# A change to a kernel

A Trainium2 kernel in raw Bass. Each change is traced through the code before it is run; then its result is given, and at the end why.

## The inputs

From the reference program:

~~~python
D_MODEL = 1024
BATCH = 1
SEQ = 256
DEPTH = 2
N_A_LAYERS = DEPTH // 2
N_B_LAYERS = DEPTH - N_A_LAYERS
N_DENSE = (DEPTH + 1) // 2
N_MOE = DEPTH // 2
HGRN_HEADS = 8
HGRN_HEAD_DIM = D_MODEL // HGRN_HEADS
HGRN_CHUNK = 64
NSA_HEADS = 16
NSA_KV_HEADS = 4
NSA_HPG = NSA_HEADS // NSA_KV_HEADS
NSA_HEAD_DIM = D_MODEL // NSA_HEADS
N_BRANCH = 3
CMP_BLOCK = 32
CMP_STRIDE = 16
CMP_HIDDEN = 256
SLC_BLOCK = 64
SLC_TOP = 16
WINDOW = 512
Q_BLOCK = 128
REL_BUCKETS = 32
REL_MAX_DIST = 2048
FFN_DIM = 2816
N_EXPERTS = 8
TOP_K = 2
EXPERT_DIM = 3584
NORM_EPS = 1e-6
NEG_INF = -1e30
FORCE_BONUS = 1e4
kernel_name = "hybrid_hgrn2_nsa_yoco_moe"
_drawn_inputs = setup_inputs
def setup_inputs(seed: int = 0) -> dict:
    key = jax.random.key(seed)
    ks = jax.random.split(key, 32)
    f32 = jnp.float32
    H, dh, G = NSA_HEADS, NSA_HEAD_DIM, NSA_KV_HEADS
    def nrm(k, shape, fan_in):
        return jax.random.normal(k, shape, f32) * fan_in ** -0.5
    def gain(k, shape):
        return 1.0 + 0.02 * jax.random.normal(k, shape, f32)
    return {
        'x': jax.random.normal(ks[0], (BATCH, SEQ, D_MODEL), f32),
        'norm_mix_g': gain(ks[1], (DEPTH, D_MODEL)),
        'norm_ffn_g': gain(ks[2], (DEPTH, D_MODEL)),
        'a_w_in': nrm(ks[3], (N_A_LAYERS, D_MODEL, 4 * D_MODEL), D_MODEL),
        'a_w_out': nrm(ks[4], (N_A_LAYERS, D_MODEL, D_MODEL), D_MODEL),
        'a_onorm_g': gain(ks[5], (N_A_LAYERS, HGRN_HEAD_DIM)),
        'lb_param': 0.1 * jax.random.normal(ks[6], (DEPTH, D_MODEL), f32),
        'kv_norm_g': gain(ks[7], (D_MODEL,)),
        'w_kv': nrm(ks[8], (D_MODEL, N_BRANCH * 2 * G * dh), D_MODEL),
        'k_norm_g': gain(ks[9], (N_BRANCH, dh)),
        'cmp_pos_k': 0.02 * jax.random.normal(ks[10], (CMP_BLOCK, dh), f32),
        'cmp_w1_k': nrm(ks[11], (CMP_BLOCK * dh, CMP_HIDDEN), CMP_BLOCK * dh),
        'cmp_w2_k': nrm(ks[12], (CMP_HIDDEN, dh), CMP_HIDDEN),
        'cmp_pos_v': 0.02 * jax.random.normal(ks[13], (CMP_BLOCK, dh), f32),
        'cmp_w1_v': nrm(ks[14], (CMP_BLOCK * dh, CMP_HIDDEN), CMP_BLOCK * dh),
        'cmp_w2_v': nrm(ks[15], (CMP_HIDDEN, dh), CMP_HIDDEN),
        'b_w_in': nrm(ks[16], (N_B_LAYERS, D_MODEL, H * dh + N_BRANCH * H), D_MODEL),
        'b_w_out': nrm(ks[17], (N_B_LAYERS, H * dh, D_MODEL), H * dh),
        'b_qnorm_g': gain(ks[18], (N_B_LAYERS, dh)),
        'rel_bias': 0.2 * jax.random.normal(ks[19], (REL_BUCKETS, H), f32),
        'ffn_w_gu': nrm(ks[20], (N_DENSE, D_MODEL, 2 * FFN_DIM), D_MODEL),
        'ffn_w_down': nrm(ks[21], (N_DENSE, FFN_DIM, D_MODEL), FFN_DIM),
        'moe_router': nrm(ks[22], (N_MOE, D_MODEL, N_EXPERTS), D_MODEL),
        'moe_w_gu': nrm(ks[23], (N_MOE, N_EXPERTS, D_MODEL, 2 * EXPERT_DIM), D_MODEL),
        'moe_w_down': nrm(ks[24], (N_MOE, N_EXPERTS, EXPERT_DIM, D_MODEL), EXPERT_DIM),
    }
def setup_inputs(seed=0):
    import zlib
    import numpy as np
    out = dict(_drawn_inputs(seed))
    spreads = {}
    factors = {'kv_norm_g': 5.87,
     'k_norm_g': 4.062,
     'cmp_pos_k': 22.76,
     'cmp_pos_v': 35.645,
     'b_qnorm_g': 3.703}
    for name, (base, spread) in spreads.items():
        noise = np.random.default_rng([zlib.crc32(name.encode()), seed]).standard_normal(out[name].shape)
        drawn = base * np.exp(spread * noise) if base else spread * noise
        out[name] = __import__('jax').numpy.asarray(drawn.astype(out[name].dtype))
    for name, factor in factors.items():
        out[name] = (out[name] * factor).astype(out[name].dtype)
    return out
~~~

## The kernel

This version passes the check below. Parts that the changes do not touch are left out, as marked.

~~~python
import math
from contextlib import ExitStack
import numpy as np
import concourse.bass as bass
from concourse import mybir
F32 = mybir.dt.float32
F32R = mybir.dt.float32r
I32 = mybir.dt.int32
U32 = mybir.dt.uint32
ALU = mybir.AluOpType
ACT = mybir.ActivationFunctionType
AX = mybir.AxisListType
P = 128
D = 1024
KC = D // P
T = 256
TT = T // P
BANKS = 8
RING, SLOT = 6, 2048
PAIRS = 3
HEADS_A = 8
CH = 32
NCH = T // CH
PER_TILE = NCH // TT
MID = CH // 2 - 1
FFN = 2816
# ... lines 27 to 29 left out
CMP, STRIDE, HID = 32, 16, 256
# ... lines 31 to 35 left out
E, ED = 8, 3584
EK = ED // P
TILE = 96
TURNS = -(-T // TILE)
ITEMS = 16
assert E + 2 * T // TILE < ITEMS and TURNS == 3
GROUPS = TILE // 32
WIDE = 1792
# ... lines 44 to 46 left out
PIECE = D // 4
# ... lines 48 to 52 left out
ITEM = tile_chunks("gate", 0) + tile_chunks("up", 0) + tile_chunks("gate", 1) + tile_chunks("dn", 0, range(KC // 2))
# ... lines 54 to 67 left out
def constants():
# ... lines 69 to 76 left out
    c["slots"] = np.tile(np.arange(TILE)[None, :], (P, 1))
# ... lines 78 to 84 left out
def layout(c):
    at, out = 0, {}
# ... lines 87 to 97 left out
ROW_O, ROW_Q, ROW_K, ROW_POS = 7 * KC, 7 * KC + 1, 7 * KC + 2, 7 * KC + 5
# ... lines 99 to 105 left out
    def job(name, bank=None, among=range(BANKS)):
# ... lines 107 to 124 left out
        for tt in range(TT):
# ... lines 126 to 131 left out
    for tt in range(TT):
# ... lines 133 to 163 left out
    for tt in ORDER:
# ... lines 165 to 193 left out
def stream_table():
# ... lines 195 to 204 left out
    raw, pair, slots, pairs = {}, {}, [0] * RING, [0] * PAIRS
# ... lines 206 to 213 left out
def trunk(nc, ins, out):
    J, JBASE, JTURN, JPER = job_table()
    HALVES, RAW, RAW_BASE, PAIR, PAIR_BASE = stream_table()
    CPOS, CWIDTH = layout(constants())
    ctx = ExitStack()
    with ctx:
        def sb(name, shape, dt=F32):
            return ctx.enter_context(nc.sbuf_tensor(name, shape, dt))
        def sem(name):
            return ctx.enter_context(nc.semaphore(name))
# ... lines 224 to 235 left out
        hT = sb("hT", [P, KC, T])
        xn = sb("xn", [P, KC, T])
# ... lines 238 to 252 left out
        ps = ctx.enter_context(nc.psum_tensor("ps", [P, BANKS, 512], F32))
# ... lines 254 to 256 left out
        def K(name):
            at, n = CPOS[name]
            return const[:, at:at + n]
        def area(at, *shape, parts=P):
            n = int(np.prod(shape))
            assert at + n <= AR, (at, n)
            v = arena[0:parts, at:at + n]
            if len(shape) == 1:
                return v
            letters = "abcd"[:len(shape)]
            return v.rearrange(f"p ({' '.join(letters)}) -> p {' '.join(letters)}",
                               **{x: s for x, s in zip(letters[1:], shape[1:])})
# ... lines 269 to 288 left out
        def state(g, a):
            if STATE_AT[g, a] is None:
                return xn[:, 2 * g - 2:2 * g, :].rearrange("p a t -> p (a t)").rearrange("p (h e) -> p h e", e=P)
# ... lines 292 to 297 left out
        OT = xn
# ... lines 299 to 312 left out
        GB = xn[:, KC - 1, :]
# ... lines 314 to 325 left out
        acc = area(2048, TT, D)
        x_rows, item_x = area(0, TT, D), area(8000, GROUPS, PIECE)
        squares = area(4096, 4, 512)
        tok_ssq, tok_rstd, tok_part = area(11122, 2, TT), area(11126, TT), area(11128, TT)
        XT = area(8768, GROUPS, KC, 32)
        SU = area(4096, GROUPS, QUARTER)
# ... lines 332 to 337 stand in the diff
        first_row, second_row = area(7472, E), area(7480, E)
        spare = area(7500, 1)
        row_f = area(7488, TT, 2)
        row_at = area(7492, TT, 2).bitcast(U32)
        third_row, row_turn = area(7512, E), area(7520, TT, E)
        row_gap, row_later = area(7504, TT, 1), area(7506, TT, 1)
# ... lines 344 to 348 left out
        tw = area(10116, TT, 3)
        oh = area(10122, TT, 2, E)
        mask, pos = area(10154, TT, E), area(10186, TT, E)
        cnt = area(10202, E)
# ... lines 353 to 358 left out
        bank_free = [sem(f"bank_free{b}") for b in range(BANKS)]
# ... lines 360 to 373 left out
        act_step, dve_step, pool_step = sem("act_step"), sem("dve_step"), sem("pool_step")
# ... lines 375 to 385 left out
        gelu_ready, sq_b, rs_b, norm_b, gates_ready = [sem(n) for n in ("gelu_ready", "sq_b", "rs_b", "norm_b", "gates_ready")]
        pc_shift, pc_exp, pc_ready = sem("pc_shift"), sem("pc_exp"), sem("pc_ready")
        row_max, exp_done, weight_ready, p_ready, pv_done = [sem(n) for n in ("row_max", "exp_done", "weight_ready", "p_ready", "pv_done")]
        top_diff, top_exp, top_sig, mask_ready = sem("top_diff"), sem("top_exp"), sem("top_sig"), sem("mask_ready")
        router_scaled, tok_squared, tok_rstd_ready = sem("router_scaled"), sem("tok_squared"), sem("tok_rstd_ready")
# ... lines 391 to 396 stand in the diff
        stored = sem("stored")
        def free_bank(eng, job):
            b, k = J[job]
            if k:
                eng.wait_ge(bank_free[b], k)
# ... lines 402 to 423 left out
        def make_hi(eng, name):
# ... lines 425 to 428 left out
            eng.activation(w_hi[:, m, :], src, ACT.Copy).then_inc(hi_ready[m], 1)
        def make_lo(eng, name):
            m, k = PAIR[name]
            eng.wait_ge(hi_ready[m], k + 1)
            eng.tensor_tensor(w_lo[:, m, :], ring[:, RAW[name][0], :], w_hi[:, m, :].bitcast(F32), ALU.subtract).then_inc(lo_ready[m], 1)
        def columns(part):
            return slice(part * 2048 // PARTS, (part + 1) * 2048 // PARTS)
# ... lines 436 to 484 left out
        def bank_count(name, i):
            b, k = JTURN[name]
            return b, JBASE[b] + k + i * JPER[b]
# ... lines 488 to 496 left out
        def _(sp):
# ... lines 498 to 512 left out
            def small_loads():
                def row_load(at, src):
                    sp.dma_start(rows[at:at + src.shape[0], 0:src.shape[1]], src).then_inc(rows_loaded, 16)
# ... lines 516 to 520 left out
                for half in range(2):
                    for at, src in ((ROW_Q, ins["b_qnorm_g"]), (ROW_K, ins["k_norm_g"])):
                        n = src.shape[0]
                        sp.dma_start(rows[at:at + n, DH * half:DH * half + DH], src).then_inc(rows_loaded, 16)
# ... lines 525 to 533 left out
            for n, name in enumerate(HALVES):
# ... lines 535 to 547 left out
                elif kind in ("ga", "up"):
                    at = (FFN if kind == "up" else 0) + 256 * c
                    sp.dma_start(by_cols, columns(gu, at, 256)).then_inc(slot_ready[s], 16)
                elif kind == "dn":
                    sp.dma_start(by_rows, down[256 * c:256 * c + 256, :].rearrange("(k p) n -> p k n", p=P)).then_inc(slot_ready[s], 16)
                elif kind in ("kv0", "k", "v"):
                    at = 512 * c + (256 if kind == "v" else 0) if kind != "kv0" else 256 * c
                    sp.dma_start(by_cols, columns(kv, at, 256)).then_inc(slot_ready[s], 16)
# ... lines 556 to 563 left out
            for n in range(E + 2 * T // TILE):
                sp.dma_start(item_rows.ap()[n], hT[0:TILE, 0:KC // 2, :].rearrange("p c t -> p (c t)")).then_inc(rows_set, 16)
            e_gu, e_down = ins["moe_w_gu"][0], ins["moe_w_down"][0]
            def load_item(i, e, slot_free):
                w_gu = e_gu[bass.ds(e, 1)].rearrange("o (p k) n -> p (o k) n", p=P)
                w_dn = e_down[bass.ds(e, 1)].rearrange("o (j p r) d -> p (o j) (r d)", j=TILES, p=P)
                for m, (kind, j, q) in enumerate(ITEM):
# ... lines 571 to 574 left out
                    else:
                        at = (ED if kind == "up" else 0) + WIDE * j
                        sp.dma_start(v, w_gu[:, q, at:at + WIDE]).then_inc(ready, 16)
# ... lines 578 to 592 left out
            n_items = sp.value_load(route[0:1, ITEMS:ITEMS + 1], min_val=E, max_val=ITEMS - 1)
# ... lines 594 to 597 left out
            for tt in range(TT):
                sp.wait_ge(combined, tt + 1)
                sp.dma_start(out[0, P * tt:P * tt + P, :], acc[:, tt, :]).then_inc(stored, 16)
            sp.wait_ge(stored, 16 * TT)
        @block.gpsimd
        def _(pool):
# ... lines 604 to 607 left out
            for b in range(4):
# ... lines 609 to 611 left out
                pool.tensor_scalar(v, v, -1.0, 1.0, ALU.mult, ALU.add).then_inc(k_ready, 1)
# ... lines 613 to 619 left out
            def add_squares(s):
                pool.wait_ge(squared, 4 * s)
                pool.tensor_tensor(xn[:, 0:4, :], xn[:, 0:4, :], xn[:, 4:8, :], ALU.add).then_inc(pool_added, 1)
                pool.wait_ge(pool_added, s)
                pool.tensor_tensor(xn[:, 0:2, :], xn[:, 0:2, :], xn[:, 2:4, :], ALU.add).then_inc(squares_added, 1)
# ... lines 625 to 630 left out
            pool.tensor_tensor(w_router[:, :, :], w_router[:, :, :], moe_gain.unsqueeze(2).to_broadcast([P, KC, E]), ALU.mult).then_inc(router_scaled, 1)
            pool.wait_ge(router_scaled, 1)
            mix_gain = cols[:, ROW_MIX + KC:ROW_MIX + 2 * KC]
            pool.tensor_tensor(w_gate[:, :, :], w_gate[:, :, :], mix_gain.unsqueeze(2).to_broadcast([P, KC, 3 * HB]), ALU.mult).then_inc(gate_folded, 1)
# ... lines 635 to 637 left out
            pool.dma_start(scratch.ap().rearrange("p h x -> h p x"),
                           biasrow[:, 0:row].unsqueeze(1).to_broadcast([HB, COPIES, row])).then_inc(rows_out, 16)
# ... lines 640 to 668 left out
            steps = [0]
            def link(ins_):
                steps[0] += 1
                ins_.then_inc(pool_step, 1)
                pool.wait_ge(pool_step, steps[0])
# ... lines 674 to 676 left out
            for tt in range(TT):
                pool.tensor_scalar(x_rows[:, tt, :], acc[:, tt, :], tok_rstd[:, tt:tt + 1], None, ALU.mult).then_inc(x_rows_ready, 1)
# ... lines 679 to 715 left out
            link(pool.tensor_tensor(earlier, earlier, row_gap, ALU.subtract))
            link(pool.tensor_tensor(later, later, row_gap, ALU.add))
            pool.tensor_copy(row_at, row_f).then_inc(row_index, 1)
            everything = item_rows.ap().rearrange("i p d -> (i p) d")
            pool.wait_ge(x_rows_ready, TT)
            pool.wait_ge(rows_set, 16 * (E + 2 * T // TILE))
            pool.wait_ge(row_index, 1)
# ... lines 723 to 727 left out
            link(pool.tensor_tensor(tw_gap, tw[:, :, 2:3], tw[:, :, 1:2], ALU.subtract))
            link(pool.tensor_tensor(tw_gap, tw_gap, row_later, ALU.mult))
            link(pool.tensor_tensor(tw[:, :, 1:2], tw[:, :, 1:2], tw_gap, ALU.add))
            pool.tensor_tensor(tw[:, :, 2:3], tw[:, :, 2:3], tw_gap, ALU.subtract).then_inc(row_index, 1)
            pool.memset(spare, 0.0).then_inc(rows_free, 1)
            pool.wait_ge(rows_free, 1)
            n_before_last = pool.value_load(route[0:1, ITEMS + 1:ITEMS + 2], min_val=E - 1, max_val=E + 2 * T // TILE - 1)
            pool.wait_ge(x_scattered, 16 * 2 * TT)
            def load_rows(i, src):
                pool.wait_ge(x_ready, i + 1)
                for n in range(4):
                    pool.dma_start(item_x[32 * n:32 * n + 32, :, :],
                                   src[:, :, PIECE * n:PIECE * n + PIECE].rearrange("o (a t) d -> t (o a) d", t=32)).then_inc(item_x_in, 16)
            def keep_rows(i):
                for n in range(2):
                    b, k = bank_count(("y", n), i)
                    pool.wait_ge(bank_free[b], k + 1)
                rows_i = item_rows.ap()[bass.ds(i, 1)]
                for n in range(4):
                    pool.dma_start(rows_i[:, :, PIECE * n:PIECE * n + PIECE].rearrange("o (a t) d -> t (o a) d", t=32),
                                   yt[32 * n:32 * n + 32, :, :]).then_inc(rows_kept, 16)
                pool.wait_ge(rows_kept, i * 64 + 64)
                pool.tensor_tensor(spare, spare, spare, ALU.add).then_inc(rows_free, 1)
            def rows_again(a):
                for tt in range(TT):
                    pool.indirect_dma_start(picked_rows[tt][a], None, everything,
                                            bass.IndirectOffsetOnAxis(row_at[:, tt, a:a + 1], 0)).then_inc(rows_back[2 * tt + a], 16)
            with pool.Fori(0, n_before_last) as i:
                load_rows(i, item_rows.ap()[bass.ds(i + 1, 1)])
                keep_rows(i)
# ... lines 758 to 764 stand in the diff
            tt, j = units[8 * n][0], n % 2
            act.activation(OT[:, 4 * j:4 * j + 4, P * tt:P * tt + P], ps[:, k, :].rearrange("p (c t) -> p c t", c=4),
                           ACT.Copy).then_inc(bank_free[k], 1)
        @block.scalar
        def _(act):
            steps = [0]
            def link(ins_):
                steps[0] += 1
                ins_.then_inc(act_step, 1)
                act.wait_ge(act_step, steps[0])
# ... lines 775 to 778 left out
            def scaled_hi(sources, gain):
                filled(act, (sources, 3))
                for b in range(4):
                    evacuated(act, (sources, b))
                    for c in (2 * b, 2 * b + 1):
                        last = act.activation(x_hi[:, T * c:T * c + T], hT[:, c, :], ACT.Copy, scale=cols[:, gain + c:gain + c + 1])
                    last.then_inc(x_hi_ready, 1)
            def square_all():
                for b in range(4):
                    act.activation(xn[:, 2 * b:2 * b + 2, :], hT[:, 2 * b:2 * b + 2, :], ACT.Square).then_inc(squared, 1)
# ... lines 789 to 797 left out
            def x_hi_of(v):
                act.activation(x_hi[:, v[0]], v[1], ACT.Copy).then_inc(x_hi_ready, 1)
# ... lines 800 to 825 left out
            for b in range(4):
                k = filled(act, ("i", b))
                act.activation(VA[:, :, 256 * b:256 * b + 256], ps[:, k, :].rearrange("p (a n) -> p a n", a=TT), ACT.Copy).then_inc(bank_free[k], 1)
# ... lines 829 to 842 left out
            def keys_out(a):
                act.wait_ge(ke_ready, 2 * a + 2)
                for tt in range(TT):
                    k = filled(act, ("KH", tt, a))
                    act.activation(KH[:, a, tt, :, :], ps[:, k, :].rearrange("p (h d) -> p h d", h=4), ACT.Copy).then_inc(bank_free[k], 1)
            def first_state(a):
                k = filled(act, ("U", 0, a, 0))
                act.activation(state(1, a), ps[:, k, :].rearrange("p (h e) -> p h e", e=P), ACT.Copy).then_inc(bank_free[k], 1)
# ... lines 851 to 891 left out
            for j in range(FFN // 256):
# ... lines 893 to 904 left out
                act.activation(hid[:, j % 2, 0, :], HF[:, j % 2, :], ACT.Copy).then_inc(hid_hi, 1)
# ... lines 906 to 961 left out
            act.activation(GH[:, :, :], turned_hid[:, :, 0:G * NCMP], ACT.Copy).then_inc(gelu_done, 1)
# ... lines 963 to 970 left out
            act.activation(KCT, ps[:, k, 0:G * NCMP], ACT.Copy).then_inc(bank_free[k], 1)
            for s in range(len(units) + LAG):
# ... lines 973 to 989 left out
                if 1 <= s <= len(units) and not both_on_pool(s - 1):
# ... lines 991 to 993 left out
                    act.activation(v, v, ACT.Copy, scale=RW[:, u, 0:1]).then_inc(p_ready, 1)
                if s >= LAG:
                    u = s - LAG
                    if units[u][0]:
# ... lines 998 to 1000 left out
                        act.activation(PTB[:, u % 4, :], ps[:, k, :], ACT.Copy).then_inc(bank_free[k], 1)
                    elif u % 2 == 1:
                        k = filled(act, ("PT", u - 1))
                        pv_release(act, u - 4)
                        act.activation(PTB[:, u % 4 - 1:u % 4 + 1, 0:T], ps[:, k, :].rearrange("p (u n) -> p u n", u=2), ACT.Copy).then_inc(bank_free[k], 1)
                    if u % 8 == 7 and u > 8:
                        heads_out(act, u // 8 - 1)
            for half in range(2):
                if half:
                    heads_out(act, 3)
                for b in (2 * half, 2 * half + 1):
                    for n in (half, half + 2):
                        evacuated(act, ("OT", n))
                    x_hi_of((slice(512 * b, 512 * b + 512), OT[:, 2 * b:2 * b + 2, :].rearrange("p c t -> p (c t)")))
# ... lines 1015 to 1018 left out
            def tokens_copied(n):
                act.activation(acc[:, n // 2, 512 * (n % 2):512 * (n % 2) + 512], ps[:, HTOK[n], :], ACT.Copy).then_inc(bank_free[HTOK[n]], 1)
# ... lines 1021 to 1029 left out
            steps[0] += TT
            act.wait_ge(act_step, steps[0])
# ... lines 1032 to 1034 left out
            act.activation(tw[:, :, 0:1], tw[:, :, 0:1], ACT.Exp, scale=-1.0).then_inc(top_exp, 1)
            act.wait_ge(small_loaded, 16 * 8)
            for n in range(2):
                filled(act, ("gather", n))
                for m in range(4):
                    c = 4 * n + m
                    last = act.activation(XT[:, :, c, :], ps[:, 6 + n, TILE * m:TILE * m + TILE].rearrange("p (a t) -> p a t", a=GROUPS),
                                          ACT.Copy, scale=x_gain[:, c:c + 1])
                last.then_inc(bank_free[6 + n], 1)
            act.activation(x_mark, eps[:, :], ACT.Copy).then_inc(x_ready, 1)
# ... lines 1045 to 1051 stand in the diff
                    for a in range(GROUPS):
# ... lines 1053 to 1058 stand in the diff
                    if n == 0:
# ... lines 1060 to 1065 stand in the diff
            def link(ins_):
                steps[0] += 1
                ins_.then_inc(dve_step, 1)
                dve.wait_ge(dve_step, steps[0])
            dve.memset(eps[:, :], EPS).then_inc(eps_set, 1)
            def residual_in(tt):
                for n in range(2):
                    k = filled(dve, ("xT", 2 * tt + n))
                    dve.tensor_copy(hT[:, 4 * n:4 * n + 4, P * tt:P * tt + P],
# ... lines 1075 to 1082 left out
            for c in range(KC):
                dve.wait_ge(x_hi_ready, c // 2 + 1)
                last = dve.scalar_tensor_tensor(x_lo[:, T * c:T * c + T], ps[:, 4 + c // 2, T * (c % 2):T * (c % 2) + T],
                                                cols[:, ROW_MIX + c:ROW_MIX + c + 1], x_hi[:, T * c:T * c + T].bitcast(F32),
                                                ALU.mult, ALU.subtract)
                if c % 2 == 1:
                    last.then_inc(x_lo_ready, 1)
            def x_lo_of(v):
                x_pieces[0] += 1
                dve.wait_ge(x_hi_ready, x_pieces[0])
                dve.tensor_tensor(x_lo[:, v[0]], v[1], x_hi[:, v[0]].bitcast(F32), ALU.subtract).then_inc(x_lo_ready, 1)
            x_pieces = [4]
            def input_lo(x):
                for b in range(4):
                    x_lo_of((slice(512 * b, 512 * b + 512), x[:, 2 * b:2 * b + 2, :].rearrange("p c t -> p (c t)")))
            def scaled_lo(gain):
                for b in range(4):
                    x_pieces[0] += 1
                    dve.wait_ge(x_hi_ready, x_pieces[0])
                    for c in (2 * b, 2 * b + 1):
                        last = dve.scalar_tensor_tensor(x_lo[:, T * c:T * c + T], hT[:, c, :], cols[:, gain + c:gain + c + 1],
                                                        x_hi[:, T * c:T * c + T].bitcast(F32), ALU.mult, ALU.subtract)
                    last.then_inc(x_lo_ready, 1)
            per_token = rstd[:, :].unsqueeze(1).to_broadcast([P, 2, T])
# ... lines 1107 to 1116 left out
            for h in range(HEADS_A):
                evacuated(dve, ("f", h // 2))
                dve.tensor_scalar(FG[:, h, :], FG[:, h, :], lbs[:, 2, h:h + 1], lbs[:, 1, h:h + 1], ALU.mult, ALU.add).then_inc(fgate_ready, 1)
# ... lines 1120 to 1125 left out
            for b in range(4):
                dve.wait_ge(logf_ready, b + 1)
                for h in (2 * b, 2 * b + 1):
                    dve.tensor_tensor_scan(BC[:, h, :], K("restart"), QM[:, h, :], 0.0, ALU.mult, ALU.add).then_inc(cum_ready, 1)
                dve.wait_ge(cum_ready, 2 * b + 2)
                v = slice(per * b, per * b + per)
                dve.tensor_sub(qm3[:, v, :], mids[:, v, :], mids[:, v, MID:MID + 1].to_broadcast([P, per, CH])).then_inc(mid_ready, 1)
                dve.tensor_sub(ke3[:, v, :], mids[:, v, CH - 1:CH].to_broadcast([P, per, CH]), mids[:, v, :]).then_inc(end_ready, 1)
# ... lines 1134 to 1142 left out
            def states(tt, a):
                dve.wait_ge(dec_ready, a + 1)
                for c in range(PER_TILE):
# ... lines 1146 to 1150 left out
                    for n in range(4):
                        at = (4 * a + n) * NCH + g
# ... lines 1153 to 1155 left out
            def gated_heads(b):
                a = b // 2
                evacuated(dve, ("g", b))
                for tt in range(TT):
                    k = filled(dve, ("O", tt, a))
                    for h in (2 * b, 2 * b + 1):
                        at = HEADS_A * tt + h
# ... lines 1163 to 1168 left out
            def heads_lo(b):
                x_pieces[0] += 1
                dve.wait_ge(x_hi_ready, x_pieces[0])
                dve.scalar_tensor_tensor(o_lo[:, 512 * b:512 * b + 512], ps[:, 6 + b % 2, :], cols[:, ROW_O:ROW_O + 1],
                                         o_hi[:, 512 * b:512 * b + 512].bitcast(F32), ALU.mult, ALU.subtract).then_inc(x_lo_ready, 1)
# ... lines 1174 to 1204 left out
            def residual(name):
                for b in range(4):
                    k = filled(dve, (name, b))
                    v = hT[:, 2 * b:2 * b + 2, :]
                    dve.tensor_tensor(v, v, ps[:, k, :].rearrange("p (c t) -> p c t", c=2), ALU.add).then_inc(bank_free[k], 1)
                    if (name, b) in PAIR and (name, b) != ("mixA", 3):
                        refill(make_lo, dve, (name, b))
                    if name == "mixB" and b == 2:
                        dve.wait_ge(tok_squared, 2)
                        dve.tensor_scalar(tok_part, tok_ssq[:, 0, :], 1.0 / D, EPS, ALU.mult, ALU.add).then_inc(tok_part_ready, 1)
# ... lines 1215 to 1219 left out
            for j in range(FFN // 256):
# ... lines 1221 to 1235 left out
                dve.tensor_tensor(hid[:, j % 2, 1, :], HF[:, j % 2, :], hid[:, j % 2, 0, :].bitcast(F32), ALU.subtract).then_inc(hid_lo, 1)
# ... lines 1237 to 1271 left out
            for s in range(2):
                dve.wait_ge(shifted, 16 * 8)
                for g in range(G):
                    src = X2[:, s, g, :]
                    src = bass.AP(src.tensor, src.offset, [src.ap[0], [2, CMP // 2], [STRIDE, NCMP]])
                    at = ROW_POS + s * CMP // 2
                    dve.tensor_tensor(RC[:, s, :, NCMP * g:NCMP * g + NCMP], src,
                                      cols[:, at:at + CMP // 2].unsqueeze(2).to_broadcast([P, CMP // 2, NCMP]),
                                      ALU.add).then_inc(rc_ready, 1)
# ... lines 1281 to 1291 left out
            def biased(s):
# ... lines 1293 to 1298 left out
                dve.tensor_tensor(lb, ps[:, k, 0:2 * w].rearrange("p (b t) -> p b t", b=2),
                                  BD[:, h:h + 1, T - w:T].to_broadcast([P, 2, w]), ALU.add).then_inc(bank_free[k], 1)
# ... lines 1301 to 1307 left out
            def cmp_scores(tt):
# ... lines 1309 to 1315 left out
                dve.tensor_tensor(pc[:, :, 0:reach], ps[:, k, 0:HB * NCMP].rearrange("p (h m) -> p h m", m=NCMP)[:, :, 0:reach],
                                  bass.AP(BD.tensor, BD.offset + ends, [BD.ap[0], [T, HB], [STRIDE, reach]]),
                                  ALU.add).then_inc(bank_free[k], 1)
                evacuated(dve, ("LC", tt))
                link(dve.reduce_max(mx, pc, AX.X))
                dve.tensor_sub(pc, pc, mx.unsqueeze(2).to_broadcast([P, HB, NCMP])).then_inc(pc_shift, 1)
            def cmp_weights(tt):
# ... lines 1323 to 1329 left out
                dve.tensor_tensor(pc, pc, wt.unsqueeze(2).to_broadcast([P, HB, NCMP]), ALU.mult).then_inc(pc_ready, 1)
# ... lines 1331 to 1368 left out
            dve.wait_ge(rows_set, 16 * (E + 2 * T // TILE))
# ... lines 1370 to 1378 left out
            link(dve.tensor_tensor(oh, K("experts").unsqueeze(1).unsqueeze(1).to_broadcast([P, TT, 2, E]),
                                   topf[:, :, 0:2].unsqueeze(3).to_broadcast([P, TT, 2, E]), ALU.is_equal))
            dve.tensor_tensor(mask, oh[:, :, 0, :], oh[:, :, 1, :], ALU.add).then_inc(mask_ready, 1)
            dve.wait_ge(mask_ready, 1)
            dve.wait_ge(tok_squared, 3)
            dve.tensor_copy(acc[:, 0, 512:D], ps[:, HTOK[1], :]).then_inc(bank_free[HTOK[1]], 1)
            k = filled(dve, ("rank",))
            r = ps[:, k, 0:TT * E].rearrange("p (a e) -> p a e", a=TT)
            link(dve.scalar_tensor_tensor(pos, r, 1.0, mask, ALU.add, ALU.mult))
            link(dve.tensor_scalar(pos, pos, 1.0, None, ALU.subtract))
            dve.tensor_copy(cnt, ps[:, k, TT * E:TT * E + E]).then_inc(bank_free[k], 1)
            evacuated(dve, ("rank",))
            dve.wait_ge(tok_rstd_ready, 1)
            for tt in range(TT):
                dve.tensor_scalar(sel[:, tt, :], K("slots"), pos[:, tt, 0:1], tok_rstd[:, tt:tt + 1], ALU.is_equal, ALU.mult).then_inc(sel_ready, 1)
            link(dve.tensor_tensor(tw[:, :, 0:1], top[:, :, 0:1], top[:, :, 1:2], ALU.subtract))
            dve.tensor_tensor(tw[:, :, 0:1], tw[:, :, 0:1], tok_rstd.unsqueeze(2), ALU.mult).then_inc(top_diff, 1)
            link(dve.memset(flag[:, 0:E], 1.0))
            for n in range(1, TURNS):
                link(dve.tensor_scalar(flag[:, E * n:E * n + E], cnt, float(TILE * n), None, ALU.is_gt))
            link(dve.tensor_tensor_scan(incl, K("ones")[:, 0:TURNS * E], flag, 0.0, ALU.mult, ALU.add))
            link(dve.tensor_scalar(cnt[:, 0:1], incl[:, TURNS * E - 1:TURNS * E], -1.0, None, ALU.add))
            dve.tensor_copy(route[:, ITEMS + 1:ITEMS + 2], cnt[:, 0:1])
            dve.tensor_copy(route[:, ITEMS:ITEMS + 1], incl[:, TURNS * E - 1:TURNS * E]).then_inc(counted, 1)
            dve.wait_ge(top_exp, 1)
            link(dve.tensor_scalar(tw[:, :, 1:2], tw[:, :, 0:1], 1.0, None, ALU.add))
            dve.reciprocal(tw[:, :, 1:2], tw[:, :, 1:2]).then_inc(top_sig, 1)
            dve.wait_ge(top_sig, 1)
            dve.tensor_tensor(tw[:, :, 2:3], tw[:, :, 0:1], tw[:, :, 1:2], ALU.mult).then_inc(top_sig, 1)
# ... lines 1408 to 1413 stand in the diff
                    for a in range(GROUPS):
                        b, k = bank_count(("gate", j, a), i)
                        dve.wait_ge(bank_free[b], k + 1)
                        b, k = bank_count(("up", j, a), i)
                        dve.wait_ge(bank_full[b], k + 1)
                        dve.tensor_tensor(SU[:, a, :], SU[:, a, :], ps[:, b, 0:QUARTER], ALU.mult).then_inc(bank_free[b], 1)
                    for a in range(GROUPS):
                        b, k = bank_count(("up", j, a), i)
                        dve.wait_ge(bank_free[b], k + 1)
                        last = dve.transpose(HT[j][:, a, :, :], SU[:, a, :].rearrange("p (f b) -> p b f", f=32))
                    last.then_inc(hidden_turned, 1)
                dve.wait_ge(item_x_in, i * 64 + 64)
                for a in range(GROUPS):
                    last = dve.transpose(XT[:, a, :, :], item_x[:, a, :].rearrange("p (f c) -> p c f", f=32))
# ... lines 1428 to 1445 stand in the diff
            def mm(o, w, x, start, stop, **kw):
                return pe.matmul(o, w, x, start=start, stop=stop, **kw)
            pe.wait_ge(ident_loaded, 16)
            pe.wait_ge(gains_loaded, 16)
            b = free_bank(pe, ("rows", 0))
            pe.transpose(ps[:, b, 0:2 * KC], rows[0:2 * KC, :], ident[0:2 * KC, 0:2 * KC]).then_inc(bank_full[b], 1)
            for tt in range(TT):
                pe.wait_ge(x_loaded[tt], 16)
                for n in range(2):
                    b = free_bank(pe, ("xT", 2 * tt + n))
                    for c in range(4):
                        last = pe.transpose(ps[:, b, P * c:P * c + P], x_in[:, tt, P * (4 * n + c):P * (4 * n + c) + P], ident)
                    last.then_inc(bank_full[b], 1)
            evacuated(pe, ("rows", 0))
            for tt in range(TT):
                pe.wait_ge(x_unit_ready, tt + 1)
                for n in range(4):
                    for c in range(2):
                        last = pe.transpose(ps[:, 4 + n, T * c + P * tt:T * c + P * tt + P],
                                            x_unit[:, tt, P * (2 * n + c):P * (2 * n + c) + P], ident)
                    if tt == TT - 1:
                        last.then_inc(unit_turned, 1)
            def keep_running(bank, n):
                for _ in range(n):
                    mm(ps[:, bank, 0:512], ident, const[:, 0:512], True, True)
            def token_product(b, tt, at, n, x, w, start, stop):
                for r in range(0, P, 32):
                    last = mm(ps[r:r + 32, b, at:at + n], x[:, P * tt + r:P * tt + r + 32], w, start, stop, skip_group_check=True)
                return last
            def norm_sum(s):
                b = free_bank(pe, ("sum", s))
                pe.wait_ge(squares_added, s)
                for c in range(2):
                    last = mm(ps[:, b, 0:T], ones, xn[:, c, :], c == 0, c == 1)
                if s == 2:
                    for tt in range(TT):
                        for c in range(2):
                            last = token_product(b, tt, T + tt, 1, xn[:, c, :], ones[:, 0:1], c == 0, c == 1)
                last.then_inc(bank_full[b], 1)
            def split_product(o, w, x, start, stop, **kw):
                mm(o, w[0], x[0], start, False, **kw)
# ... lines 1487 to 1493 left out
            def project(name, wait_x):
# ... lines 1495 to 1497 left out
                def sweep(weights, part, first, final):
                    for m in range(2):
                        for c in range(KC):
                            if wait_x and m == 0 and c % 2 == 0 and weights is w_hi:
# ... lines 1502 to 1530 left out
            pe.transpose(ps[:, b, 0:ROWS], rows[0:ROWS, :], ident[0:ROWS, 0:ROWS]).then_inc(bank_full[b], 1)
# ... lines 1532 to 1555 left out
            def chunk_scores():
# ... lines 1557 to 1560 left out
                for tt in range(TT):
                    for h in range(HEADS_A):
                        at = CH * (HEADS_A * tt + h)
# ... lines 1564 to 1574 left out
            def state_values(tt, a):
# ... lines 1576 to 1579 left out
                for n in range(4):
                    h = 4 * a + n
                    for c in chunks:
                        g = PER_TILE * tt + c
                        last = mm(ps[CH * c:CH * c + CH, b, P * n:P * n + P], QS[:, h, CH * g:CH * g + CH], state(g, a)[:, n, :], False, n == 3,
                                  skip_group_check=True)
# ... lines 1586 to 1656 left out
            mm(ps[0:HB, b, :], tb[:, :], OH[:, 0:2 * T], True, True).then_inc(bank_full[b], 1)
# ... lines 1658 to 1661 left out
            for br in (1, 2):
# ... lines 1663 to 1666 left out
                mm(ps[:, b, :], halves, ksq[br - 1], True, True).then_inc(bank_full[b], 1)
# ... lines 1668 to 1674 left out
            for n in range(4):
                pe.wait_ge(query_squared, n + 1)
                b = free_bank(pe, ("qsum", n))
                mm(ps[:, b, :], halves, qsq[:, 2 * n:2 * n + 2, :], True, True).then_inc(bank_full[b], 1)
# ... lines 1679 to 1702 left out
            def turned(u):
                tt = units[u][0]
                scaled = [both_on_pool(x) for x in range(u + 1)]
                if scaled.count(False):
                    pe.wait_ge(p_ready, scaled.count(False))
                pe.wait_ge(p2_ready, u + 1 + scaled.count(True))
                b = free_bank(pe, ("PT", u)) if turned_with(u) == u else J[("PT", turned_with(u))][0]
                for br in range(2):
                    for s in range(tt + 1):
                        at = P * ((tt + 1) * br + s) + T * (u - turned_with(u))
# ... lines 1713 to 1715 left out
            def values(u):
# ... lines 1717 to 1727 left out
                for br in range(2):
                    for s in range(tt + 1):
                        at = P * ((tt + 1) * br + s)
# ... lines 1731 to 1765 left out
            mm(ps[:, b, 0:G * NCMP], halves, kcsq, True, True).then_inc(bank_full[b], 1)
# ... lines 1767 to 1811 left out
            mm(ps[:, b, 2 * E:3 * E], ones, mask[:, 1, :], False, True, skip_group_check=True).then_inc(bank_full[b], 1)
# ... lines 1813 to 1826 left out
            def item_products(i):
                def free(name):
                    b, k = bank_count(name, i)
                    pe.wait_ge(bank_free[b], k)
                    return b
                def input_chunk(m, kind, j, c):
                    w = chunk_arrived(pe, m, i)
                    for a in range(GROUPS):
                        b = free((kind, j, a)) if c == 0 else JTURN[(kind, j, a)][0]
                        for n in range(4):
                            last = mm(ps[32 * n:32 * n + 32, b, 0:QUARTER], XT[:, a, c, :], w[:, QUARTER * n:QUARTER * n + QUARTER],
# ... lines 1838 to 1842 left out
                def down_row(j, r):
                    first, final = j == 0 and r == 0, j == TILES - 1 and r == ROWS_DN - 1
                    for a in range(GROUPS):
# ... lines 1846 to 1848 left out
                        at = PIECE * (a % 2)
                        for n in range(4):
                            q, piece = divmod(4 * r + n, PIECES)
                            w = chunk_slot(CHUNK_AT[("dn", j, q)])[0]
                            last = mm(ps[32 * n:32 * n + 32, b, at:at + PIECE], HT[j][:, a, r, :], w[:, PIECE * piece:PIECE * piece + PIECE],
                                      first and a % 2 == 0, final, skip_group_check=True)
                        if final and a:
                            last.then_inc(bank_full[b], 1)
                    if not final and any((4 * r + n) % PIECES == PIECES - 1 for n in range(4)):
                        last.then_inc(chunk_used, 1)
                pe.wait_ge(x_ready, i + 1)
                for m, (kind, j, q) in enumerate(ITEM):
                    if kind != "dn":
                        input_chunk(m, kind, j, q)
# ... lines 1863 to 1878 stand in the diff
    import concourse.bacc as _bacc
    from concourse import mybir as _mybir
    from concourse.bass_utils import run_bass_kernel_spmd as _run
    nc = _bacc.Bacc("TRN2", target_bir_lowering=False, num_devices=1)
    arrays, ins = {}, {}
# ... lines 1884 to 1893 left out
~~~

## The check

Each version is built for the chip and then run in the instruction-level simulator with its race detector on. The run must end, and the outputs must be finite and agree with the reference within bounds. A version can fail by a data race, a semaphore race, a deadlock, NaN or inf, wrong values, a read of memory that it has not written, or a refusal by the build. The simulator fills memory that was never written with NaN and refuses most reads of bytes that still belong to an earlier tile.

## Change 1, to the kernel above

~~~diff
--- before.py
+++ after.py
@@ -332,6 +332,10 @@
         HT = [between[:, j, 0:GROUPS * QUARTER].rearrange("p (a b t) -> p a b t", a=GROUPS, t=32) for j in range(TILES)]
         yt = area(6144, GROUPS, PIECE)
         x_mark = area(7536, 1)
+        last_at, in_rows = area(7540, TT, 1), area(7544, TT, 1)
+        last_base = area(7548, 1)
+        last_sel = [hT[:, 3 * tt:3 * tt + 3, :].rearrange("p c t -> p (c t)")[:, 0:GROUPS * P].rearrange("p (a n t) -> p a n t", a=GROUPS, n=4) for tt in range(TT)]
+        last_turned = xn[:, 0:GROUPS, :]
         sel = area(7168, TT, TILE)
         picked_rows = [[area(11400 + 2048 * a + D * tt, D) for a in range(2)] for tt in range(TT)]
         at_row, row_hit = area(7424, TT, E), area(7440, TT, 2, E)
@@ -391,6 +395,8 @@
         tok_part_ready = sem("tok_part_ready")
         counted, routed = sem("counted"), sem("routed")
         row_index, rows_kept, rows_free, x_scattered, rows_back, combined = sem("row_index"), sem("rows_kept"), sem("rows_free"), sem("x_scattered"), [sem(f"rows_back{n}") for n in range(2 * TT)], sem("combined")
+        last_sel_ready, last_sel_turned, last_sel_kept, last_added = [sem(n) for n in ("last_sel_ready", "last_sel_turned", "last_sel_kept", "last_added")]
+        rows_added, last_at_ready = sem("rows_added"), sem("last_at_ready")
         sel_ready, x_ready, x_rows_ready, item_x_in = [sem(n) for n in ("sel_ready", "x_ready", "x_rows_ready", "item_x_in")]
         more_ready = [sem(f"more_ready{s}") for s in range(DEEP - RING)]
         chunk_used, hidden_turned, x_turned = sem("chunk_used"), sem("hidden_turned"), sem("x_turned")
@@ -758,7 +764,6 @@
             pool.wait_ge(row_index, 2)
             load_rows(n_before_last, item_rows.ap()[bass.ds(n_before_last - 1, 1)])
             rows_again(0)
-            keep_rows(n_before_last)
             rows_again(1)
         def heads_out(act, n):
             k = filled(act, ("OT", n))
@@ -1045,7 +1050,7 @@
             act.preload_act_table_set("silu_and_others")
             act.wait_ge(counted, 1)
             n_items = act.value_load(route[0:1, ITEMS:ITEMS + 1], min_val=E, max_val=ITEMS - 1)
-            with act.Fori(0, n_items) as i:
+            def item_out(i):
                 for j in range(TILES):
                     if j:
                         act.wait_ge(hidden_turned, i * TILES + j)
@@ -1053,6 +1058,10 @@
                         b, k = bank_count(("gate", j, a), i)
                         act.wait_ge(bank_full[b], k + 1)
                         act.activation(SU[:, a, :], ps[:, b, 0:QUARTER], ACT.Silu).then_inc(bank_free[b], 1)
+                if i is FIRST:
+                    act.wait_ge(last_sel_turned, 1)
+                    act.activation(last_turned[:, 0:2, :], ps[:, 0, :].rearrange("p (a t) -> p a t", a=2), ACT.Copy)
+                    act.activation(last_turned[:, 2, :], ps[:, 1, 0:T], ACT.Copy).then_inc(last_sel_kept, 1)
                 for n in range(2):
                     b, k = bank_count(("y", n), i)
                     act.wait_ge(bank_full[b], k + 1)
@@ -1060,6 +1069,10 @@
                         kept(act, i)
                     groups = slice(0, 2) if n == 0 else slice(2, GROUPS)
                     act.activation(yt[:, groups, :], ps[:, b, 0:PIECE * (2 - n)].rearrange("p (a d) -> p a d", d=PIECE), ACT.Copy).then_inc(bank_free[b], 1)
+            FIRST = 0
+            item_out(FIRST)
+            with act.Fori(1, n_items) as i:
+                item_out(i)
         @block.vector
         def _(dve):
             steps = [0]
@@ -1408,6 +1421,15 @@
             for n in range(4):
                 evacuated(dve, ("htok", n))
             dve.wait_ge(counted, 1)
+            dve.wait_ge(row_index, 2)
+            link(dve.tensor_scalar(last_base, cnt[:, 0:1], float(TILE), None, ALU.mult))
+            link(dve.tensor_scalar(last_at, row_f[:, :, 1:2], last_base, None, ALU.subtract))
+            link(dve.tensor_scalar(in_rows, last_at, 0.0, None, ALU.is_lt))
+            slots = K("slots").rearrange("p (a t) -> p a t", a=GROUPS).unsqueeze(2).to_broadcast([P, GROUPS, 4, 32])
+            for tt in range(TT):
+                last = dve.tensor_scalar(last_sel[tt], slots, last_at[:, tt, :], tw[:, tt, 2:3], ALU.is_equal, ALU.mult)
+            link(last)
+            dve.tensor_tensor(tw[:, :, 2:3], tw[:, :, 2:3], in_rows, ALU.mult).then_inc(last_sel_ready, 1)
             n_items = dve.value_load(route[0:1, ITEMS:ITEMS + 1], min_val=E, max_val=ITEMS - 1)
             with dve.Fori(0, n_items) as i:
                 for j in range(TILES):
@@ -1428,18 +1450,17 @@
                 last.then_inc(x_turned, 1)
                 dve.wait_ge(x_turned, i + 1)
                 dve.tensor_tensor(XT, XT, x_gain[:, :].unsqueeze(1).unsqueeze(3).to_broadcast([P, GROUPS, KC, 32]), ALU.mult).then_inc(x_ready, 1)
-            dve.wait_ge(row_index, 2)
+            dve.wait_ge(last_sel_ready, 1)
             for a in range(2):
                 for tt in range(TT):
                     dve.wait_ge(rows_back[2 * tt + a], 16)
-                    if a:
-                        dve.wait_ge(dve_step, steps[0])
-                    last = dve.scalar_tensor_tensor(acc[:, tt, :], picked_rows[tt][a], tw[:, tt, a + 1:a + 2], acc[:, tt, :], ALU.mult, ALU.add)
-                    if a == 0:
-                        steps[0] += 1
-                        last.then_inc(dve_step, 1)
-                    else:
-                        last.then_inc(combined, 1)
+                    dve.wait_ge(rows_added, TT * a)
+                    dve.scalar_tensor_tensor(acc[:, tt, :], picked_rows[tt][a], tw[:, tt, a + 1:a + 2], acc[:, tt, :], ALU.mult, ALU.add).then_inc(rows_added, 1)
+            dve.wait_ge(rows_added, 2 * TT)
+            for tt in range(TT):
+                dve.wait_ge(last_added, tt + 1)
+                v = acc[:, tt, :].rearrange("p (n d) -> p n d", n=4)
+                dve.tensor_tensor(v, v, ps[:, 4 * tt:4 * tt + 4, 0:PIECE], ALU.add).then_inc(combined, 1)
         @block.tensor
         def _(pe):
             ident, ones, halves = K("ident"), K("ones"), K("halves")
@@ -1863,16 +1884,41 @@
                         continue
                     if q == 0:
                         pe.wait_ge(hidden_turned, i * TILES + j + 1)
+                        if j == 1 and i is FIRST:
+                            last_sel_turn()
                     chunk_arrived(pe, m, i)
                     for r in range(ROWS_DN):
                         if (4 * r + 3) // PIECES == q:
                             down_row(j, r)
+            def last_sel_turn():
+                pe.wait_ge(last_sel_ready, 1)
+                for a in range(2):
+                    evacuated_turn = bank_count(("gate", 1, a), FIRST)
+                    pe.wait_ge(bank_free[evacuated_turn[0]], evacuated_turn[1] + 1)
+                for a in range(GROUPS):
+                    for tt in range(TT):
+                        at = T * (a % 2) + P * tt
+                        last = pe.transpose(ps[:, a // 2, at:at + P], last_sel[tt][:, a, :, :].rearrange("p n t -> p (n t)"), ident)
+                last.then_inc(last_sel_turned, 1)
+            FIRST = 0
             for i in range(E - 1):
                 item_products(i)
+                if i == FIRST:
+                    pe.wait_ge(last_sel_kept, 1)
             pe.wait_ge(counted, 1)
             n_items = pe.value_load(route[0:1, ITEMS:ITEMS + 1], min_val=E, max_val=ITEMS - 1)
             with pe.Fori(E - 1, n_items) as i:
                 item_products(i)
+            for n in range(2):
+                b, count = bank_count(("y", n), n_items - 1)
+                pe.wait_ge(bank_free[b], count + 1)
+            for tt in range(TT):
+                for a in range(GROUPS):
+                    for n in range(4):
+                        r = slice(32 * n, 32 * n + 32)
+                        last = mm(ps[:, 4 * tt + n, 0:PIECE], last_turned[r, a, P * tt:P * tt + P], yt[r, a, :],
+                                  a == 0, a == GROUPS - 1, skip_group_check=True)
+                last.then_inc(last_added, 1)
 _OUT = (1, T, D)
 def kernel(**inputs):
     import numpy as _np
~~~

### Trace

1. The diff, in order.
   - Allocation: new `last_at`, `in_rows`, `last_base` at arena 7540 to 7548, `last_sel` over `hT`, `last_turned` over `xn[:, 0:3]`.
   - Semaphores: six added, of which `last_at_ready` is unused.
   - Pool: `keep_rows(n_before_last)` removed.
   - ACT: loop body becomes `item_out`, peeled at item 0, with two copies out of banks 0 and 1.
   - DVE before the loop: five links, two selector writes, one scaling of `tw`.
   - DVE after the loop: `rows_added` replaces `dve_step`, and a final add from PSUM is added.
   - PE: six transposes in item 0, 24 products after the loop into all eight banks.

2. Allocation. Printed neighbours end at `row_turn` 7520..7536 and `x_mark` 7536; the new areas are 7540..7542, 7544..7546 and 7548. `item_x` starts at 8000. No printed area overlaps; the left-out lines 344 to 348 cannot be checked. `last_sel[tt]` takes 384 words from chunk 3*tt: chunks 0,1 and 3,4. 384 = 3*4*32, so the rearrange is consistent.

3. Is `hT` still being read when DVE writes `last_sel`? The SP copies into `item_rows` read chunks 0 to 3; DVE earlier has `dve.wait_ge(rows_set, 16 * (E + 2 * T // TILE))`, all 13 copies. The token transposes are finished because `evacuated(dve, ("htok", n))` runs for n = 0..3 just above. The router result was consumed before `mask`. No later printed read of `hT` exists. Whether a weight slot aliases `hT` or `xn` lies in left-out lines.

4. Selector arithmetic. `cnt[:, 0:1]` is written under `link` as n_items - 1, so `last_base` = 96*(n_items-1). With 8 items it is 672; a second row at 680 gives `last_at` 8 and `in_rows` 0; one at 200 gives -472 and 1. Pool swaps earlier and later rows and weights, then raises `row_index` to 2, which DVE awaits. Column 1 is the later row. A token's two experts differ, so only the later row can be in the last item. The integers are exact in fp32.

5. Could the new scaling of `tw` overtake the selector reads? `link(last)` waits on the second selector; DVE is strict FIFO by the Trainium skill's tensor and PSUM pages, and the wait stands before the in-place multiply. Each of `last_base`, `last_at`, `in_rows` is linked before its reader, which matters because the Vector page warns that a same-engine read-after-write needs a semaphore. Two pointer scalars are both fp32. Closed.

6. Does the earlier `row_index` wait create a cycle? Pool reaches its second increment after `x_rows_ready`, `rows_set`, `row_index` 1 and the weight operations. The weights' producer, `top_sig`, is raised by DVE above this point. No printed Pool wait before it needs an item product. The lines 723 to 727 are left out, but Pool waits on `x_ready` only in `load_rows`, later.

7. Item 0 on PE. At `dn`, j=1, q=0, PE waits `hidden_turned` 2, then `last_sel_turn` waits `last_sel_ready` and the evacuations of `("gate", 1, 0)` and `("gate", 1, 1)`. It then writes banks 0 and 1: a=0 at 0..255, a=1 at 256..511 of bank 0, a=2 at 0..255 of bank 1. The table giving gate banks is left out. The code waits exactly two gate jobs for two banks, consistent with gates at 0 and 1; `hidden_turned` 2 also means all gate and up banks are drained. Only the y banks hold open sums; a y bank at 0 or 1 would be damaged, which unseen lines decide.

8. Item 0 on ACT. After both j, ACT waits `last_sel_turned`, copies banks 0 and 1 into `last_turned`, and raises `last_sel_kept`. PE still has to finish down j=1 and does not need ACT for it, so y completes. PE then waits `last_sel_kept` before item 1 can write bank 0. `i is FIRST` is true for integer 0 and false for a loop value. ACT trips are 0, then 1..n_items-1, so semaphore formulas remain the same.

9. Removed `keep_rows(n_before_last)`. It carried the waits on both y `bank_free` counts, on `rows_kept`, and an increment of `rows_free`. For n=8, Pool's loop keeps items 0..6: `rows_kept` reaches 448, `rows_free` 8. ACT's guard in item 7 concerns item 6's use of `yt`; its definition is left out, but the value for an earlier keep is reached. `rows_again(1)` now gathers without the last item's outputs. Rows in the last item are the scattered or preset input rows: written, finite, and multiplied by the zeroed weight. Earlier items' rows landed by `rows_kept`. Its destination 13448..15496 is written earlier than before, during the last item; no printed buffer with visible bounds overlaps.

10. Final products. PE waits both y `bank_free` counts at n_items-1, so `yt` is complete; nothing overwrites it afterwards. Transposing `last_sel[tt][:, a]` puts copy n and slot t on partition 32n+t. `yt[32n+t, a]` holds piece n of row 32a+t. The product is [32,128] transposed times [32,256]: 128 tokens by piece n, summed over a = 0..2. This is the intended row selection.

11. Row tiles 0, 32, 64, 96 may run concurrently. The PSUM page says different row tiles may not share a bank. Bank 4*tt+n always belongs to row tile 32n, and a=0 clears only that bank. Each output is 1 KiB in one bank. Unused slots multiply finite values by zero, thanks to the preset rows.

12. Final DVE add. `rows_added` reaches 2 after the first pass and 4 after the second; waits are 0,0,2,2, then 4. `last_added` tt+1 precedes reads of four banks, while PE may write the other four. The view [P,4,256] matches and only one input is PSUM. `combined` rises once per tt, 2 in total, as SP expects. The race on `acc` closes.

13. Weighed: no printed line produces a failure. The riskiest access is the transpose into banks 0 and 1 inside item 0, closed by the gate evacuation waits, `hidden_turned` 2 and `last_sel_kept`; residual doubt is the unseen bank table and aliases of `hT`, `xn` and the second gathered rows. The forecast is a pass.

Verdict before the run: it passes the check (chance of passing: 77 in 100).

### Result

The version passed the check.

## Why change 1 passed

A near version failed with a data race:

~~~text
PsumBankConflict: PSUM bank conflict (core 0): DVE READ(ps) and the earlier PE WRITE(ps) both use PSUM bank 0, partitions 0-31, and nothing orders them: the earlier instruction is PE instruction #9806 and engine DVE is only synchronized with PE instructions through #9797.
Prior Instruction I-14504 :  PE Matmult out=[dt.float32@ps_set+256:[[4096, 128], [1, 256]]] in=[dt.float32@arena_set+6656:[[15500, 32], [1, 256]], dt.float32@xn_set+640:[[2048, 32], [1, 128]]] start_tensor_calc=False stop_tensor_calc=True tile_size=(32, 128) tile_position=(0, 0) 
[cut]
~~~

From that version to this one:

~~~diff
--- before.py
+++ after.py
@@ -1461,5 +1461,5 @@
                 dve.wait_ge(last_added, tt + 1)
                 v = acc[:, tt, :].rearrange("p (n d) -> p n d", n=4)
-                dve.tensor_tensor(v, v, ps[:, 0:4, PIECE * tt:PIECE * tt + PIECE], ALU.add).then_inc(combined, 1)
+                dve.tensor_tensor(v, v, ps[:, 4 * tt:4 * tt + 4, 0:PIECE], ALU.add).then_inc(combined, 1)
         @block.tensor
         def _(pe):
@@ -1917,5 +1917,5 @@
                     for n in range(4):
                         r = slice(32 * n, 32 * n + 32)
-                        last = mm(ps[:, n, PIECE * tt:PIECE * tt + PIECE], last_turned[r, a, P * tt:P * tt + P], yt[r, a, :],
+                        last = mm(ps[:, 4 * tt + n, 0:PIECE], last_turned[r, a, P * tt:P * tt + P], yt[r, a, :],
                                   a == 0, a == GROUPS - 1, skip_group_check=True)
                 last.then_inc(last_added, 1)
~~~

It holds because the final products give each token tile its own PSUM banks. PE writes `ps[:, 4 * tt + n, 0:PIECE]`: `tt` 0 uses banks 0 to 3 and `tt` 1 uses banks 4 to 7. DVE waits for `last_added` at `tt + 1` and reads `ps[:, 4 * tt:4 * tt + 4, 0:PIECE]`, so its first read can run while PE fills the other four banks.

The near version put both tiles in banks 0 to 3, at columns `PIECE * tt`. The message pairs a DVE read with PE #9806, a write at `ps_set+256` in bank 0 that covers 128 partitions, and names the conflict on partitions 0-31. Its operands, `arena_set+6656` (`yt` group 2) and `xn_set+640` (`last_turned` group 2, `tt` 1), mark it as the `tt` 1 product with `n` 0. `last_added` 1 orders only the `tt` 0 products, hence "only synchronized with PE instructions through #9797".

The columns are disjoint, but the PSUM page's rule and the message both work by bank and 32-partition quadrant. That page says such a collision is a real hardware error; neither version's run shows the chip.

The trace in hindsight. Step 12 decided it: `last_added` "precedes reads of four banks, while PE may write the other four", with step 11 fixing the banks and the row tiles.

One false count: step 1 says "five links". The hunk has four: `last_base`, `last_at`, `in_rows` and `link(last)`. Nothing rested on it.

Steps 2, 3, 7 and 9 leaned on left-out lines: arena and weight-slot aliases, the bank table and ACT's guard. The pass settles those doubts for the simulator only. Step 13 called the item 0 transposes the riskiest access; the near run failed instead in the final products, which steps 11 and 12 had closed.

To carry over. When PE results are handed to DVE in parts by a counting semaphore, check that the part read and the parts still being written lie in different PSUM banks or quadrants; disjoint columns do not separate them.
